# A change to a kernel

A Trainium2 kernel in raw Bass. Each change is traced through the code before it is run; then its result is given, and at the end why.

## The inputs

From the reference program:

~~~python
D_MODEL = 1024
BATCH = 1
SEQ = 1024
DEPTH = 1
DEC_BATCH = 8
DEC_SEQ = 1
PAST_LEN = 1024
PAGE_SIZE = 128
D_MIX = D_MODEL
RET_HEADS = 4
RET_DK = 128
RET_DV = 128
RET_QK_WIDTH = RET_HEADS * RET_DK
RET_WIDTH = RET_HEADS * RET_DV
RET_CHUNK = 128
ROPE_BASE = 10000.0
SWA_Q_HEADS = 8
SWA_KV_HEADS = 2
SWA_HD = 64
SWA_GROUP = SWA_Q_HEADS // SWA_KV_HEADS
SWA_WIDTH = SWA_Q_HEADS * SWA_HD
SWA_KV_WIDTH = SWA_KV_HEADS * SWA_HD
WINDOW = 128
SWA_BLOCK = WINDOW
IN_WIDTHS = (RET_QK_WIDTH, RET_QK_WIDTH, RET_WIDTH, RET_WIDTH, SWA_WIDTH, SWA_KV_WIDTH, SWA_KV_WIDTH)
D_IN = sum(IN_WIDTHS)
IN_SPLITS = tuple(int(v) for v in np.cumsum(IN_WIDTHS)[:-1])
PEER_HEADS = 8
PEER_N_KEYS = 128
PEER_N_EXPERTS = PEER_N_KEYS * PEER_N_KEYS
PEER_D_QUERY = 256
PEER_D_HALF = PEER_D_QUERY // 2
PEER_TOPK = 16
PEER_BLOCK = 128
RMS_EPS = 1e-6
kernel_name = "hymba_retention_swa_sink_peer_step"
_drawn_inputs = setup_inputs
def setup_inputs(seed: int = 0) -> dict:
    key = jax.random.key(seed)
    ks = jax.random.split(key, 15)
    f = jnp.float32
    nrm = lambda k, shp, sc: jax.random.normal(k, shp, f) * sc
    return {
        "x_prompt": nrm(ks[0], (BATCH, SEQ, D_MODEL), 1.0),
        "x_sample": nrm(ks[1], (DEC_BATCH, DEC_SEQ, D_MODEL), 1.0),
        "state_ret": nrm(ks[2], (DEC_BATCH, RET_HEADS, RET_DK, RET_DV), 1.0),
        "cache_swa_k": nrm(ks[3], (DEC_BATCH, WINDOW, SWA_KV_HEADS, SWA_HD), 1.0),
        "cache_swa_v": nrm(ks[4], (DEC_BATCH, WINDOW, SWA_KV_HEADS, SWA_HD), 1.0),
        "norm1_g": 1.0 + nrm(ks[5], (D_MODEL,), 0.02),
        "w_in": nrm(ks[6], (D_MODEL, D_IN), D_MODEL ** -0.5),
        "swa_sinks": nrm(ks[7], (SWA_Q_HEADS,), 0.5),
        "w_out": nrm(ks[8], (D_MIX, D_MODEL), D_MIX ** -0.5),
        "norm2_g": 1.0 + nrm(ks[9], (D_MODEL,), 0.02),
        "peer_w_q": nrm(ks[10], (D_MODEL, PEER_HEADS * PEER_D_QUERY), D_MODEL ** -0.5),
        "peer_sub_keys": nrm(ks[11], (PEER_HEADS, 2, PEER_N_KEYS, PEER_D_HALF), PEER_D_HALF ** -0.5),
        "peer_u": nrm(ks[12], (PEER_N_EXPERTS, D_MODEL), D_MODEL ** -0.5),
        "peer_v": nrm(ks[13], (PEER_N_EXPERTS, D_MODEL), PEER_HEADS ** -0.5),
        "final_g": 1.0 + nrm(ks[14], (D_MODEL,), 0.02),
    }
def setup_inputs(seed=0):
    import zlib
    import numpy as np
    out = dict(_drawn_inputs(seed))
    spreads = {}
    factors = {'swa_sinks': 30.469, 'final_g': 8.122}
    for name, (base, spread) in spreads.items():
        noise = np.random.default_rng([zlib.crc32(name.encode()), seed]).standard_normal(out[name].shape)
        drawn = base * np.exp(spread * noise) if base else spread * noise
        out[name] = __import__('jax').numpy.asarray(drawn.astype(out[name].dtype))
    for name, factor in factors.items():
        out[name] = (out[name] * factor).astype(out[name].dtype)
    return out
~~~

## The kernel

This version passes the check below. Parts that the changes do not touch are left out, as marked.

~~~python
from contextlib import ExitStack
import numpy as np
import concourse.bass as bass
from concourse import mybir
F32 = mybir.dt.float32
U32 = mybir.dt.uint32
ALU = mybir.AluOpType
ACT = mybir.ActivationFunctionType
AX = mybir.AxisListType.X
P = 128
D = 1024
KC = D // P
SEQ = 1024
NB = SEQ // P
NS = 8
NTOK = SEQ + NS
SPAD = 32
RH, HD = 4, 128
QH, KVH, SD = 8, 2, 64
GRP = QH // KVH
D_IN = 4 * RH * HD + QH * SD + 2 * KVH * SD
C_Q, C_K, C_V, C_G = 0, 512, 1024, 1536
# ... lines 23 to 26 left out
PH, TK, NK = 8, 16, 128
# ... lines 28 to 31 left out
RING = 8
ROWW = 2 * D
HP = P // 2
# ... lines 35 to 59 left out
S_SCALE = SD ** -0.5
# ... lines 61 to 65 left out
class Steps:
    def __init__(self, eng, sem):
        self.eng, self.sem, self.n = eng, sem, 0
    def did(self, ins):
        self.n += 1
        ins.then_inc(self.sem, 1)
    def sync(self):
        self.eng.wait_ge(self.sem, self.n)
# ... lines 74 to 84 left out
    gap, at = divmod(q - EARLY, HALFWAY - EARLY)
# ... lines 86 to 99 left out
    eng.nop(nofuse=True)
def build(nc, A, out):
    ctx = ExitStack()
    with ctx:
        def sb(name, shape, dt=F32):
            return ctx.enter_context(nc.sbuf_tensor(name, shape, dt))
        def sem(name):
            return ctx.enter_context(nc.semaphore(name))
        ring = sb("ring", [P, RING * ROWW])
        keyw = sb("keyw", [P, KC, NSC])
        wo = sb("wo", [P, KC, D])
        columns = sb("columns", [P, D_IN + 512])
        work = sb("work", [P, 2 * D])
# ... lines 113 to 116 left out
        gfb = sb("gfb", [P, D])
# ... lines 118 to 122 left out
        ident = sb("ident", [P, P])
# ... lines 124 to 134 left out
        qsT, proj = columns[:, 0:512], columns[:, 512:]
        ps = ctx.enter_context(nc.psum_tensor("ps", [P, 8, 512], F32))
        acc = ps[:, 0:2, :].rearrange("p a b -> p (a b)")
        quarter = [ps[g * SPAD:g * SPAD + NS, 0, 0:256] for g in range(4)]
        F = [ps[:, 2 + i, :] for i in range(6)]
        SA, SB = F[5], F[4]
# ... lines 141 to 144 left out
        row_u = [ring[:, r * ROWW:r * ROWW + D] for r in range(RING)]
# ... lines 146 to 149 left out
        at = [0]
# ... lines 151 to 155 left out
        hs1, hs2, fs1, fs2 = cols(1), cols(1), cols(1), cols(1)
        ssum, srec = cols(8), cols(8)
        dot, gel = cols(RING), cols(RING)
# ... lines 159 to 169 left out
        wof = wo[:].rearrange("p k n -> p (k n)")
# ... lines 171 to 174 left out
        part = space(ring[:, RING // 2 * ROWW:RING * ROWW])
        w_resting = [part(KC * LW) for _ in RESTING]
        wbuf.append(ring[:, RING // 2 * ROWW:RING // 2 * ROWW + KC * CW])
        x_spare = [part(D) for _ in range(2)]
        wo_first = by_k(ring[:, RING // 2 * ROWW:RING * ROWW])
        token_places = [h, xlo, xhi, *x_spare]
        place_of, use_of = [0, 1, 2, 3, 4, 1, 2, 3, 4], [1, 1, 1, 1, 1, 2, 2, 2, 2]
        swp = [h, proj]
        part = space(wof)
# ... lines 184 to 188 left out
        part = space(wof)
        xT_late = part(4 * D + KC * SPAD)
        stg_late = [part(LW) for _ in range(STG - 3)] + stg_wide
        w_late = [part(KC * LW) for _ in range(2)]
        part = space(wof)
        projs, ropes = part(D_IN), part(256)
        quarters = wof[:, KC * D - D_IN:]
        sT, ss, sr, pts, osT = part(96), part(64), part(P), part(64), part(32)
        prod = part(512)[0:NS, :]
        kw, vw, kwT = part(D).rearrange("p (s c) -> p s c", s=NS), part(D).rearrange("p (s c) -> p s c", s=NS), part(D)
        late_at = D_IN + 256 + 96 + 64 + P + 64 + 32 + 512
# ... lines 200 to 205 stand in the diff
            return tiles[:, n * D + k * P:n * D + (k + 1) * P]
        def of_sample(tiles, k):
            return tiles[:, 4 * D + k * SPAD:4 * D + (k + 1) * SPAD]
# ... lines 209 to 232 left out
        ld_wo, ld_wo_first = sem("ld_wo"), sem("ld_wo_first")
        ld_xT, ret_taken = sem("ld_xT"), sem("ret_taken")
        keyw_mm, keyw_out = sem("keyw_mm"), sem("keyw_out")
        root_in, root_out = sem("root_in"), sem("root_out")
# ... lines 237 to 251 left out
        mixT_mm, mixT_out, o_mm, x2_ready = sem("mixT_mm"), sem("mixT_out"), sem("o_mm"), sem("x2_ready")
        x2T_mm, x2T_out, sc_mm, sc_out = sem("x2T_mm"), sem("x2T_out"), sem("sc_mm"), sem("sc_out")
        best_shift, best_exp, topk_done = sem("best_shift"), sem("best_exp"), sem("topk_done")
        idx_taken, acc_out = sem("idx_taken"), sem("acc_out")
        gates_taken, x2_swapped, x2_taken = sem("gates_taken"), sem("x2_swapped"), sem("x2_taken")
        moved = [sem("moved0"), sem("moved1")]
        ld_row = [sem(f"ld_row{r}") for r in range(RING)]
        dots, gelus, diags, used = sem("dots"), sem("gelus"), sem("diags"), sem("used")
        residual_in, y_ready, st_y = sem("residual_in"), sem("y_ready"), sem("st_y")
        st_misc, st_state = sem("st_misc"), sem("st_state")
        sm = {n: sem("smp_" + n) for n in (
# ... lines 263 to 269 stand in the diff
        x_p = A["x_prompt"].rearrange("a t d -> (a t) d")
        x_s = A["x_sample"].rearrange("a t d -> (a t) d")
        y_p = out[0].rearrange("a t d -> (a t) d")
        y_s = out[1].rearrange("a t d -> (a t) d")
        N_CONST = 9 + NS
        block = ctx.enter_context(nc.Block())
        def rows_of(vector, n):
            return vector.rearrange("(a n) -> a n", a=1).to_broadcast([P, n])
        @block.sync
        def _(sp):
            def load_x(n):
                if n >= 5:
                    sp.wait_ge(counted, n - 3)
                elif n >= 3:
# ... lines 284 to 286 left out
            def load_w(c):
                if c >= 3:
                    sp.wait_ge(pj_mm, c - 2)
                if c == 0:
                    sp.dma_start(wbuf[0][:, 0:KC * LW], A["w_in"][0]).then_inc(ld_w_half, 16)
                    sp.dma_start(wbuf[0][:, KC * LW:], A["w_in"][1]).then_inc(ld_w[0], 16)
                    return
                sp.dma_start(wbuf[c % 3].rearrange("p (a f) -> p a f", a=2),
                             A["w_in"][2 * c:2 * c + 2].rearrange("a p f -> p a f")).then_inc(ld_w[c % 3], 16)
            def load_wqT(n):
# ... lines 297 to 300 left out
                sp.dma_start(wqT[n % 4], A["wqT"][n]).then_inc(ld_wq[n % 4], 16)
            def load_late(l):
# ... lines 303 to 309 left out
                sp.dma_start(buf, A["w_in"][l % LCH]).then_inc(landed, 16)
# ... lines 311 to 318 left out
            def late_loads():
# ... lines 320 to 323 left out
                for part_ in range(2):
# ... lines 325 to 327 left out
                    sp.dma_start(xT_late[:, 0:4 * D].rearrange("p (n f) -> p n f", n=4),
                                 A["xT"][4:8].rearrange("n p f -> p n f")).then_inc(ld_xT, 16)
                    sp.dma_start(xT_late[:, 4 * D:], A["xT_sample"]).then_inc(ld_xT, 16)
# ... lines 331 to 338 left out
            def sample():
# ... lines 340 to 343 left out
                sp.dma_start(ropes[0:NS, :], A["c_rope"][SEQ:NTOK, :]).then_inc(sm["columns"], 16)
                sp.dma_start(kw, A["cache_swa_k"]).then_inc(sm["kw"], 16)
                yield SAMPLE_AT + 9
                sp.wait_ge(sm["merged"], 3)
                sp.dma_start(proj_rows[SEQ:NTOK, C_KS:D_IN], projs[0:NS, C_KS:D_IN]).then_inc(sm["own_kv"], 16)
                sp.dma_start(vw, A["cache_swa_v"]).then_inc(sm["vw"], 16)
# ... lines 350 to 353 left out
                yield SAMPLE_AT + 14
# ... lines 355 to 361 left out
                yield SAMPLE_AT + 20
# ... lines 363 to 365 left out
                sp.dma_start(out[7], vw).then_inc(st_misc, 16)
                yield SAMPLE_AT + 47
                sp.wait_ge(sm["ov"], 1)
# ... lines 369 to 375 stand in the diff
                sp.wait_ge(topk_done, b * 2 + (half + 1))
                sp.dma_start(stage[HP:P, half, 0], moving[0:HP, half]).then_inc(moved[half], 16)
                sp.dma_start(stage[0:HP, half, 1], moving[HP:P, half]).then_inc(moved[half], 16)
            def load_early_columns(b):
# ... lines 380 to 382 left out
                sp.dma_start(columns[:, 512 - ROPE:512 + C_V], proj_d[b * P:(b + 1) * P, 0:EARLY_COLUMNS]
                             ).then_inc(ld_proj, 16)
            def load_columns(b):
                sp.dma_start(columns[:, 512 + C_V:], proj_d[b * P:(b + 1) * P, EARLY_COLUMNS:]).then_inc(ld_rest, 16)
# ... lines 387 to 389 left out
            def load_wo(b):
# ... lines 391 to 393 left out
                elif b == 2:
                    sp.wait_ge(pj_mm, NCH + HALFWAY)
                    late_stored(HALFWAY)
                elif b == 3:
                    sp.wait_ge(pj_mm, NCH + len(PIECES))
                    late_stored(len(PIECES))
                else:
                    sp.wait_ge(st_state, 16)
                sp.dma_start(wof, A["w_out"]).then_inc(ld_wo, 16)
            def store_y(b):
                sp.wait_ge(y_ready, b + 1)
                sp.dma_start(y_p[b * P:(b + 1) * P, :], xT).then_inc(st_y, 16)
            sp.dma_start(xT_first, A["xT"][0]).then_inc(ld_xT_first, 16)
            sp.dma_start(g1c, A["norm1_g"].rearrange("(k p) -> p k", p=P), allow_slow_non_contiguous=True).then_inc(ld_g1, 16)
# ... lines 408 to 411 left out
            for dst, src in [(ident[:], A["c_ident"]), (fold[:], A["c_fold"])]:
                sp.dma_start(dst, src).then_inc(ld_first, 16)
            loads = [(rope, A["c_rope"][0:P, :]), (qdec, A["c_qdec"]), (kdec, A["c_kdec"]),
                     (dmaskT[:].rearrange("p h m -> p (h m)"), A["c_dmaskT"]), (wmask[:], A["c_wmask"]),
                     (mask0, A["c_wmask0"]), (sinkb, rows_of(A["swa_sinks"], QH)), (iota16, A["c_iota"]),
                     (merge, A["c_merge"])]
            loads += [(sinks64[s * QH:(s + 1) * QH, :], A["swa_sinks"].rearrange("(q a) -> q a", a=1))
# ... lines 419 to 423 left out
            sp.dma_start(skT, A["sub_keysT"]).then_inc(ld_skT, 16)
            sp.dma_start(xT_early.rearrange("p (n f) -> p n f", n=3), A["xT"][1:4].rearrange("n p f -> p n f")
# ... lines 426 to 429 left out
            sp.dma_start(wo_first.rearrange("p k n -> p (k n)"), A["w_out"]).then_inc(ld_wo_first, 16)
# ... lines 431 to 437 left out
            sp.dma_start(proj_d[P:SEQ, 0:ROPE], A["c_rope"][P:SEQ, :]).then_inc(st_rope, 16)
# ... lines 439 to 480 left out
            sp.wait_ge(st_y, 16 * NB)
            sp.wait_ge(residual_in, NB)
            sp.dma_start(h[0:NS, :], x_s).then_inc(ld_res, 16)
            sp.wait_ge(mixs_ready, NB)
# ... lines 485 to 495 stand in the diff
            def fetch(r, experts):
                nc.gpsimd.indirect_dma_start(row[r], None, A["peer_uv"],
# ... lines 498 to 501 left out
            for b in range(NB):
                for half in range(2):
# ... lines 504 to 506 left out
                    for unit in range(half * SLOTS // 2, (half + 1) * SLOTS // 2):
                        if b == 0 and unit == RING // 2:
# ... lines 509 to 511 left out
                        fetch(unit % RING, idxg[:, half, unit % 2, unit // 2 % HPAIRS:unit // 2 % HPAIRS + 1])
            pool.wait_ge(sm["idx8"], 1)
            for hd in range(PH):
# ... lines 515 to 517 left out
        def _(pe):
            def T(o, i, n=P):
                return nc.tensor.transpose(o, i, ident[0:n, 0:n])
# ... lines 521 to 580 left out
            def sample():
# ... lines 582 to 610 left out
                for s in range(NS):
                    for j in range(KVH):
                        o = (SA[:, 128:160], SB[:, 0:32])[j]
# ... lines 614 to 617 left out
                yield SAMPLE_AT + 29
                pe.wait_ge(sm["s_out"], 1)
                T(SA[0:64, 160:288], ss).then_inc(sm["sr"], 1)
                yield SAMPLE_AT + 41
                pe.wait_ge(sm["p"], 1)
                T(SA[:, 288:352], sr[0:64, :], 64).then_inc(sm["pT"], 1)
                yield SAMPLE_AT + 46
# ... lines 625 to 628 left out
                for s in range(NS):
                    for j in range(KVH):
                        for half in range(2):
                            mm = nc.tensor.matmul(ov[half * SD:(half + 1) * SD, 2 * j:2 * j + 2, s],
# ... lines 633 to 673 stand in the diff
                t.then_inc(qkT_mm, 1)
                yield 15
                pe.wait_ge(qkT_out, b + 1)
                for hh in range(RH):
                    mm = nc.tensor.matmul(F[0][:, hh * P:(hh + 1) * P], xT[:, 512 + hh * P:512 + (hh + 1) * P],
# ... lines 679 to 683 left out
                for j in range(4):
                    T(F[2][:, j * P:(j + 1) * P], proj[:, C_QS + j * P:C_QS + (j + 1) * P])
                T(F[3][:, 0:P], proj[:, C_KS:C_VS]).then_inc(qsT_mm, 1)
                yield 19
                for hh in range(RH):
                    nc.tensor.matmul(F[1][:, hh * P:(hh + 1) * P], xT[:, hh * P:(hh + 1) * P], state[:, hh, :],
                                     start=True, stop=True)
# ... lines 691 to 698 stand in the diff
                mm.then_inc(kv_mm, 1)
                mixed[0] = b + 1
                yield 20
# ... lines 702 to 705 left out
                for hh in range(RH):
                    mm = nc.tensor.matmul(F[0][:, hh * P:(hh + 1) * P], x2[:, hh * P:(hh + 1) * P],
                                          proj[:, C_V + hh * P:C_V + (hh + 1) * P], start=True, stop=True)
# ... lines 709 to 712 left out
                for j in range(KVH):
# ... lines 714 to 717 left out
                    for q in range(8):
                        t = T(heads_of(j)[q // 4][:, q % 4 * P:(q % 4 + 1) * P], swp[j][:, q * P:(q + 1) * P])
# ... lines 720 to 741 left out
            def picking(b, rows, at):
                yield at
                if rows == P:
                    pe.wait_ge(mixT_out, b + 1)
# ... lines 746 to 778 left out
                if rows == P:
                    yield at + 44
                    pe.wait_ge(sc_out, b * 2 + 1)
# ... lines 782 to 800 left out
            def add_pair(b, p):
                pe.wait_ge(diags, b * PAIRS + (p + 1))
# ... lines 803 to 833 left out
            for b in range(NB):
# ... lines 835 to 837 left out
                for p in range(PAIRS):
# ... lines 839 to 842 left out
                    sample_due = advance(sample_, sample_due, b * TICKS + tick)
                    if b == NB - 1 and p == SPREAD_PAIR:
                        due = advance(steps, due, NB * TICKS)
# ... lines 846 to 853 stand in the diff
                for r in (2 * p, 2 * p + 1):
                    for g in range(4):
# ... lines 856 to 861 stand in the diff
            def copy(o, i, **kw_):
                return nc.scalar.activation(o, i, ACT.Copy, **kw_)
            roots = Steps(act, root_in)
            sample_roots = Steps(act, sm["root_in"])
            def root(o, of=roots, out_=root_out):
                of.n += 1
                of.sync()
                nc.scalar.activation(o, o, ACT.Sqrt).then_inc(out_, 1)
            def first_out(c):
                act.wait_ge(pj_mm, c + 1)
                copy(proj[:, c * CW:(c + 1) * CW], F[c % BANKS][:, 0:CW], scale=tok_root[:, 0:1]).then_inc(pj_out, 1)
            def late_out(q):
                act.wait_ge(pj_mm, NCH + q + 1)
                if q >= STG:
                    act.nop(nofuse=True)
                    act.wait_ge(st_pj[q % STG], 16 * (q // STG))
                if q == 0:
                    act.nop(nofuse=True)
# ... lines 880 to 882 left out
                copy(late_stage(q), F[4 + q % 2][:, 0:LW], **scale).then_inc(pj_out, 1)
# ... lines 884 to 895 left out
            def sample():
# ... lines 897 to 904 left out
                copy(sT, SA[:, 0:96]).then_inc(sm["qT_out"], 1)
                act.wait_ge(sm["kwT"], 1)
                copy(kwT[:, 0:512], SB).then_inc(sm["kwT_out"], 1)
                nc.scalar.activation(projs[0:NS, C_G:C_G + 512], projs[0:NS, C_G:C_G + 512], ACT.Silu
                                     ).then_inc(sm["silu_out"], 1)
                yield SAMPLE_AT + 22
                act.wait_ge(sm["kwT"], 2)
                copy(kwT[:, 512:1024], SB).then_inc(sm["kwT_out"], 1)
                yield SAMPLE_AT + 27
                act.wait_ge(sm["s"], 1)
                sv = ss.rearrange("p (s j i) -> p j s i", s=NS, j=KVH)
                for j in range(KVH):
                    src = (SA[:, 128:160], SB[:, 0:32])[j]
                    ins = copy(sv[:, j], src.rearrange("p (s i) -> p s i", s=NS), scale=S_SCALE)
                ins.then_inc(sm["s_out"], 1)
                yield SAMPLE_AT + 36
                act.wait_ge(sm["nmax"], 1)
                nc.scalar.activation(sr[0:64, :], sr[0:64, :], ACT.Exp, bias=n64[0:64, :],
                                     accum_out=r64[0:64, :])
                nc.scalar.activation(e64[0:64, :], sinks64[0:64, :], ACT.Exp, bias=n64[0:64, :]
                                     ).then_inc(sm["exp"], 1)
                yield SAMPLE_AT + 44
                act.wait_ge(sm["pT"], 1)
                copy(pts, SA[:, 288:352]).then_inc(sm["pT_out"], 1)
# ... lines 929 to 940 stand in the diff
                yield 15
                act.wait_ge(qkT_mm, b + 1)
# ... lines 943 to 947 left out
                me.did(copy(kTb[:, P:2 * P], F[3][:, 0:P]))
                copy(qsT[:], F[2]).then_inc(qsT_out, 1)
                yield 24
                act.wait_ge(ret_mm, b + 1)
                nc.scalar.activation(x2[:, 0:512], proj[:, C_G:C_G + 512], ACT.Silu).then_inc(silu_ready, 1)
                for j in range(KVH):
                    yield 26 + 6 * j
                    act.wait_ge(sw_nmax, b * 2 + (j + 1))
                    for q in range(GRP):
                        of = swp[j][:, q * 256:(q + 1) * 256]
                        me.did(nc.scalar.activation(of, of, ACT.Exp, bias=nmx[:, j * GRP + q:j * GRP + q + 1],
                                                    accum_out=rs[:, j * GRP + q:j * GRP + q + 1]))
                    own = es[:, j * GRP:(j + 1) * GRP]
                    nc.scalar.activation(own, own, ACT.Exp).then_inc(sw_exp, 1)
                    if j == 0:
                        yield 28
                        root(rstd)
                    yield 31 + 6 * j
                    act.wait_ge(pT_mm, b * 2 + (j + 1))
                    for n in range(2):
                        ins = copy(swp[j][:, n * 512:(n + 1) * 512], heads_of(j)[n])
                    ins.then_inc(pT_out, 1)
# ... lines 970 to 974 left out
                copy(xT, FF(0, 2)).then_inc(mixT_out, 1)
            def picking(b, rows, at):
# ... lines 977 to 988 left out
                for half in range(2):
                    yield at + 29 + half * 16 if b else at + 26 + half * 11
                    act.wait_ge(sc_mm, b * 4 + (2 * half + 2))
                    copy(proj[0:rows, half * D:(half + 1) * D], FF(2 * half, 2 + 2 * half)[0:rows, :]
                         ).then_inc(sc_out, 1)
# ... lines 994 to 1017 left out
            def weigh(b, p):
# ... lines 1019 to 1022 left out
                for side in range(2):
                    ins = copy(row_u[r + side][:, 0:HP], gdiag[:, p % 2 * 2 + side], scale=gel[:, r + side:r + side + 1])
                ins.then_inc(diags, 1)
# ... lines 1026 to 1029 left out
            def begin(b):
                take_gates(b, 0)
                gate_diagonals(0)
            def sum_out(b):
                act.wait_ge(x2_taken, b + 2)
                act.nop(nofuse=True)
                act.wait_ge(used, b * SLOTS + (SLOTS + RING))
# ... lines 1037 to 1051 left out
            for b in range(NB):
                begin(b)
                if b:
                    sum_out(b - 1)
                for p in range(PAIRS):
                    tick = 2 * p + 1
                    weigh(b, p)
                    if b and p == 1:
                        root(fs2)
# ... lines 1061 to 1066 left out
            act.nop(nofuse=True)
            act.wait_ge(used, NB * SLOTS + RING)
            copy(xT, acc).then_inc(acc_out, 1)
            root(fs2)
# ... lines 1071 to 1077 stand in the diff
            tt = nc.vector.tensor_tensor
            stt = nc.vector.scalar_tensor_tensor
            ts = nc.vector.tensor_scalar
            def tell(sem_, n=1):
                v.nop(nofuse=True).then_inc(sem_, n)
# ... lines 1083 to 1087 left out
            tell(zeroed, 1)
            tell(st_y, 16)
            tell(used, RING)
            tell(keyw_out, 2)
            sample_roots = Steps(v, sm["root_out"])
            def root_begin(o, i, scale, into=root_in):
                ts(o, i, scale, EPS, ALU.mult, ALU.add).then_inc(into, 1)
# ... lines 1095 to 1099 left out
            def root(o, i, scale):
                root_begin(o, i, scale)
                root_end(o)
# ... lines 1103 to 1139 left out
            def rotate(rows, pj, rp, temp):
# ... lines 1141 to 1152 left out
                for half, (a, b_, op) in enumerate(((0, 1, ALU.subtract), (2, 3, ALU.add))):
# ... lines 1154 to 1156 left out
            def gated_norm(rows, pj, o, sq, silu, sums, root_, silu_sem, count, done, at=0, between=(), into=root_in, of=roots):
                ov = o.rearrange("p (h e) -> p h e", h=RH)
                me.did(tt(sq, o, o, ALU.mult))
                me.sync()
                yield at
                me.did(nc.vector.tensor_reduce(sums[0:rows, :], sq.rearrange("p (h e) -> p h e", h=RH), AX, ALU.add))
                me.sync()
                root_begin(root_[0:rows, :], sums[0:rows, :], 1.0 / HD, into)
                yield at + 2
                yield from between
                yield at + 5
                root_end(root_[0:rows, :], of)
                me.did(tt(ov, ov, root_[0:rows, :].rearrange("p (h a) -> p h a", a=1).to_broadcast([rows, RH, HD]),
                          ALU.mult))
                yield at + 6
                v.wait_ge(silu_sem, count)
# ... lines 1173 to 1178 stand in the diff
                v.nop(nofuse=True)
                v.wait_ge(sm["merged"], 3)
                whole(rotate(NS, projs, ropes, rope_tmp))
                me.did(tt(prod, projs[0:NS, C_Q:C_Q + 512], projs[0:NS, C_K:C_K + 512], ALU.mult))
                me.sync()
                me.did(nc.vector.tensor_reduce(qk[0:NS, :], prod.rearrange("p (h e) -> p h e", h=RH), AX,
                                               ALU.add))
                me.sync()
                tell(sm["roped"])
                yield SAMPLE_AT + 33
# ... lines 1189 to 1195 left out
                ts(n64[0:64, :], m64[0:64, :], -1.0, None, ALU.mult).then_inc(sm["nmax"], 1)
                yield SAMPLE_AT + 39
                v.wait_ge(sm["exp"], 1)
                me.did(tt(m64[0:64, :], r64[0:64, :], e64[0:64, :], ALU.add))
                me.sync()
                me.did(nc.vector.reciprocal(m64[0:64, :], m64[0:64, :]))
# ... lines 1202 to 1212 stand in the diff
                              STEP_DECAY[hh], None, ALU.mult))
                me.sync()
                for hh in range(RH):
                    me.did(stt(o_s[:, hh * P:(hh + 1) * P], projs[0:NS, C_V + hh * P:C_V + (hh + 1) * P],
# ... lines 1217 to 1232 stand in the diff
                yield 8
                if first:
                    v.wait_ge(ld_const, 16 * N_CONST)
                    v.nop(nofuse=True)
                    v.wait_ge(pj_out, 3)
                else:
                    v.wait_ge(st_y, b * 16)
                    v.nop(nofuse=True)
                    v.wait_ge(ld_proj, b * 16)
                    v.nop(nofuse=True)
                yield from rotate(P, proj, rope, work)
                tell(roped)
                yield 12
                tt(x2[:, 512:1024].rearrange("p (h e) -> p h e", h=RH),
                   proj[:, C_K:C_K + 512].rearrange("p (h e) -> p h e", h=RH),
                   kdec.rearrange("p (h a) -> p h a", a=1).to_broadcast([P, RH, HD]), ALU.mult).then_inc(kd_ready, 1)
                yield 18
                v.wait_ge(st_mm, b + 1)
                tt(x2[:, 0:512], F[0], dmaskT[:].rearrange("p h m -> p (h m)"), ALU.mult).then_inc(stm_ready, 1)
# ... lines 1252 to 1254 left out
                me.did(tt(o.rearrange("p (h e) -> p h e", h=RH), F[1].rearrange("p (h e) -> p h e", h=RH),
                          qdec.rearrange("p (h a) -> p h a", a=1).to_broadcast([P, RH, HD]), ALU.mult))
# ... lines 1257 to 1286 left out
            def sliding(b, j, mask):
# ... lines 1288 to 1302 left out
                ts(nmx[:, of], mx[:, of], -1.0, None, ALU.mult).then_inc(sw_nmax, 1)
# ... lines 1304 to 1349 left out
            def choose(b, half, rows, at):
# ... lines 1351 to 1359 left out
                tt(g3, b3, b3[:, :, 0:1].to_broadcast([rows, HH, TK]), ALU.subtract).then_inc(best_shift, 1)
# ... lines 1361 to 1363 left out
            def number(b, half, rows, at):
# ... lines 1365 to 1392 left out
                if rows < P:
                    tt(g3, g3, srec[0:rows, 0:HH].rearrange("p (h a) -> p h a", a=1).to_broadcast([rows, HH, TK]),
                       ALU.mult).then_inc(topk_done, 1)
# ... lines 1396 to 1401 left out
                for side in range(2):
                    tok = slice(side * HP, (side + 1) * HP)
                    for which, to in ((side, stage[tok, half, side]), (1 - side, moving[tok, half])):
                        heads = slice(which * 2, which * 2 + 2)
                        nc.vector.tensor_copy(to[:, 0].bitcast(U32), num[tok, which * HPAIRS:(which + 1) * HPAIRS])
                        ins = tt(to[:, 1].rearrange("p (h k) -> p h k", h=2), g3[tok, heads],
                                 srec[tok, heads].rearrange("p (h a) -> p h a", a=1).to_broadcast([HP, 2, TK]), ALU.mult)
                ins.then_inc(topk_done, 1)
# ... lines 1410 to 1415 left out
            def picking(b, rows, at):
# ... lines 1417 to 1432 left out
                stt(xv, hv, hs2[0:rows, :], g2b[0:rows, :], ALU.mult, ALU.mult).then_inc(x2_ready, 1)
                for half in range(2):
                    begin = at + TOPK_AT + half * HALF_TICKS
# ... lines 1436 to 1458 left out
            def expert_dot(b, unit):
                r = unit % RING
                v.wait_ge(ld_row[r], b * (ROUNDS * 16) + (unit // RING * 16 + 16))
                ins = stt(row_u[r], row_u[r], 1.0, (xlo, xhi)[unit % 2][:], ALU.mult, ALU.mult,
                          accum_out=dot[:, r:r + 1])
                if unit % 2:
                    ins.then_inc(dots, 1)
# ... lines 1466 to 1470 left out
            def block_out_end():
                root_end(fs2)
                stt(xT, xT, fs2, gfb[:], ALU.mult, ALU.mult).then_inc(y_ready, 1)
# ... lines 1474 to 1490 left out
            for b in range(NB):
                take_over(b)
                for unit in range(SLOTS):
# ... lines 1494 to 1505 left out
                    if b == NB - 1 and unit == 2 * SPREAD_PAIR + 8:
                        v.wait_ge(sm["rowsx"], 1)
                        pick = qsT[:, P:2 * P]
                        both = proj[:, 0:2 * P]
                        for n in range(2):
                            me.did(tt(both[:, n * P:(n + 1) * P], F[2][:, n * P:(n + 1) * P], pick, ALU.mult))
                        me.sync()
                        me.did(nc.vector.tensor_reduce(proj[:, 256:256 + 2 * PH],
                                                       both.rearrange("p (n k) -> p n k", k=TK), AX, ALU.add))
                        me.sync()
                        nc.vector.tensor_copy(idx8[:], proj[:, 256:256 + PH]).then_inc(sm["idx8"], 1)
            xr = xlo[:]
            v.wait_ge(dots, NB * PAIRS)
            v.nop(nofuse=True)
            me.did(nc.vector.tensor_copy(xr, FF(0, 2)))
            me.sync()
# ... lines 1522 to 1548 stand in the diff
HALF_TICKS = 26
LATER_PACE = 1.3
LAST_AT = 10
SECOND_AT = PICK_AT + TOPK_AT + HALF_TICKS
SPREAD_PAIR = 48
_INS = ["x_prompt", "x_sample", "state_ret", "cache_swa_k", "cache_swa_v", "norm1_g", "swa_sinks", "w_out",
        "norm2_g", "final_g"]
_OUTS = [(1, SEQ, D), (NS, 1, D), (1, RH, HD, HD), (1, P, KVH, SD), (1, P, KVH, SD), (HD, NS, RH, HD),
         (P, NS, KVH * SD), (P, NS, KVH * SD)]
def constants():
# ... lines 1559 to 1570 left out
    pick = np.tile(t[:, None] % TK == np.arange(TK)[None, :], (1, PH))
    out = {
# ... lines 1573 to 1575 left out
        "c_dmaskT": dmask.reshape(P, RH * P),
        "c_qdec": np.exp((t[:, None] + 1.0) * LOG_DECAY[None, :]),
        "c_kdec": np.exp((P - 1.0 - t[:, None]) * LOG_DECAY[None, :]),
        "c_iota": np.tile(np.arange(TK), (P, 1)),
# ... lines 1580 to 1585 stand in the diff
    }
    return {k: np.ascontiguousarray(v.astype(f)) for k, v in out.items()}
def kernel(**inputs):
    import concourse.bacc as _bacc
    from concourse.bass_utils import run_bass_kernel_spmd as _run
# ... lines 1591 to 1598 left out
    arrays["xT_sample"] = np.zeros((P, KC, SPAD), np.float32)
    arrays["xT_sample"][:, :, 0:NS] = np.asarray(inputs["x_sample"]).reshape(NS, KC, P).transpose(2, 1, 0)
    arrays["xT_sample"] = arrays["xT_sample"].reshape(P, KC * SPAD)
# ... lines 1602 to 1620 left out
~~~

## The check

Each version is built for the chip and then run in the instruction-level simulator with its race detector on. The run must end, and the outputs must be finite and agree with the reference within bounds. A version can fail by a data race, a semaphore race, a deadlock, NaN or inf, wrong values, a read of memory that it has not written, or a refusal by the build. The simulator fills memory that was never written with NaN and refuses most reads of bytes that still belong to an earlier tile. The race detector takes semaphore waits and drains, with what follows from them, as order. Queue order serves between TensorE's matmuls and transposes, except in the row-tile case below; on another engine it does not order a compute instruction's write after an earlier compute instruction's read, whatever the distance. It also counts as data races, when nothing orders them, two engines on one PSUM bank and 32-partition quadrant, reads included; two matmuls from different row tiles of one tiling mode into one bank and quadrant; and two Pool instructions in which different Q7 cores both read or both write the same 16 partitions, the cores being counted from each operand's start partition. A wait on an engine's compute instruction covers its earlier compute instructions. Most reads of SBUF or PSUM bytes last written under another tensor's name are refused, padding included.

## Change 1, to the kernel above

~~~diff
--- before.py
+++ after.py
@@ -200,6 +200,7 @@
         st_s = wof[:, late_at:late_at + 4 * D].rearrange("p (s h e) -> p s h e", s=NS, h=RH)
         rope_tmp = wof[:, late_at + 2 * D:late_at + 4 * D]
         sel8, o_s = projs[:, C_Q:C_Q + D], projs[0:NS, C_QS:C_QS + 512]
+        same, gf_quarters = wof[:, 0:P], wof[:, P:P + 256]
         def token_rows(n):
             return NS if n == NB else P
         def of_tile(tiles, n, k):
@@ -263,7 +264,7 @@
             "kw", "vw", "sel", "qT", "qT_out", "kwT", "kwT_out", "s", "s_out", "sr", "nmax", "exp", "p", "pT",
             "pT_out", "qS", "qS_out", "qSn", "mixr", "mixT", "mixT_out", "vb", "vb_used", "st", "spread", "idx8",
             "rowsx", "roped", "columns", "silu_out", "ov", "st_in", "quarters", "merge_mm", "merged", "own_kv",
-            "root_in", "root_out")}
+            "root_in", "root_out", "last_sel", "last_sq", "last_sum")}
         proj_d = nc.dram_tensor("proj_scratch", [NTOK, ROPE + D_IN], F32).ap()
         proj_rows = proj_d[:, ROPE:]
         quarters_d = nc.dram_tensor("quarters_scratch", [P, D_IN], F32).ap()
@@ -369,7 +370,7 @@
                 sp.wait_ge(st_misc, 64)
                 sp.dma_start(st_s, A["state_ret"]).then_inc(sm["st_in"], 16)
                 sp.dma_start(sel8[0:NS, :], A["c_sel8"]).then_inc(sm["st_in"], 16)
-                yield SAMPLE_AT + 91
+                yield SAMPLE_AT + 83
                 sp.wait_ge(sm["st"], 1)
                 sp.dma_start(out[5], st_s).then_inc(st_state, 16)
             def move_picks(b, half):
@@ -485,11 +486,19 @@
             sp.dma_start(out[2][0].rearrange("h d e -> d h e"), state[:]).then_inc(st_misc, 16)
             sp.dma_start(qsT[0:NS, 0:P], A["c_spread"]).then_inc(sm["sel"], 16)
             sp.dma_start(qsT[:, P:2 * P + NS], A["c_pick"]).then_inc(sm["sel"], 16)
+            sp.wait_ge(x2_taken, NB)
+            sp.wait_ge(sc_out, NB * 2 + 2)
+            sp.dma_start(same, A["c_same"]).then_inc(sm["last_sel"], 16)
+            for g in range(4):
+                sp.dma_start(gf_quarters[g * SPAD:(g + 1) * SPAD, :],
+                             A["final_g"][g * 256:(g + 1) * 256].rearrange("(a n) -> a n", a=1).to_broadcast([SPAD, 256])
+                             ).then_inc(sm["last_sel"], 16)
             sp.wait_ge(y_ready, NB)
             sp.dma_start(y_p[(NB - 1) * P:NB * P, :], xT).then_inc(st_y, 16)
             sp.wait_ge(y_ready, NB + 1)
-            sp.dma_start(y_s, work[0:NS, 0:D]).then_inc(st_y, 16)
-            sp.wait_ge(st_y, 16 * (NB + 2))
+            for g in range(4):
+                sp.dma_start(y_s[:, g * 256:(g + 1) * 256], work[g * SPAD:g * SPAD + NS, 0:256]).then_inc(st_y, 16)
+            sp.wait_ge(st_y, 16 * (NB + 5))
             sp.wait_ge(st_misc, 80)
         @block.gpsimd
         def _(pool):
@@ -633,41 +642,41 @@
                                                   vw[:, s, j * SD:(j + 1) * SD], pv[:, s, j, :, half],
                                                   start=True, stop=True)
                 mm.then_inc(sm["ov"], 1)
-                yield SAMPLE_AT + 54
-                pe.wait_ge(sm["st_in"], 32)
                 for hh in range(RH):
+                    yield SAMPLE_AT + 54 + 2 * hh
+                    if hh == 0:
+                        pe.wait_ge(sm["st_in"], 32)
                     for s in range(NS):
                         mm = nc.tensor.matmul(SA[:, 96 + hh * NS + s:97 + hh * NS + s], st_s[:, s, hh, :],
                                               sT[:, hh * NS + s:hh * NS + s + 1], start=True, stop=True)
                 mm.then_inc(sm["qS"], 1)
-                yield SAMPLE_AT + 59
-                pe.wait_ge(sm["qS_out"], 1)
-                for hh in range(RH):
-                    t = T(SB[0:NS, hh * P:(hh + 1) * P], osT[:, hh * NS:(hh + 1) * NS])
-                t.then_inc(sm["qSn"], 1)
-                yield SAMPLE_AT + 71
+                yield SAMPLE_AT + 62
+                pe.wait_ge(sc_out, 8)
+                pe.wait_ge(x2_taken, 4)
+                for s in range(NS):
+                    if s:
+                        yield SAMPLE_AT + 62 + 2 * s
+                    if s == 2:
+                        pe.wait_ge(sm["qS_out"], 1)
+                        for hh in range(RH):
+                            t = T(SB[0:NS, hh * P:(hh + 1) * P], osT[:, hh * NS:(hh + 1) * NS])
+                        t.then_inc(sm["qSn"], 1)
+                    if s >= 4:
+                        pe.wait_ge(sm["vb_used"], s - 3)
+                    nc.tensor.matmul(F[s % 4], sel8[0:NS, s * P:(s + 1) * P], projs[0:NS, C_V:C_V + 512],
+                                     start=True, stop=True).then_inc(sm["vb"], 1)
+                yield SAMPLE_AT + 78
                 pe.wait_ge(sm["mixr"], 1)
                 for hh in range(RH):
                     t = T(SA[:, 384 + hh * NS:384 + (hh + 1) * NS],
                           projs[0:NS, C_MIX + hh * P:C_MIX + (hh + 1) * P], NS)
                 t.then_inc(sm["mixT"], 1)
-                yield SAMPLE_AT + 76
-                pe.wait_ge(sm["mixT_out"], 2)
-                pe.wait_ge(sc_out, 8)
-                pe.wait_ge(x2_taken, 4)
-                for s in range(NS):
-                    if s == 6:
-                        yield SAMPLE_AT + 82
-                    if s >= 6:
-                        pe.wait_ge(sm["vb_used"], s - 5)
-                    nc.tensor.matmul(F[(s + 4) % 6], sel8[0:NS, s * P:(s + 1) * P], projs[0:NS, C_V:C_V + 512],
-                                     start=True, stop=True).then_inc(sm["vb"], 1)
             def mixing(b):
                 yield 13
                 if b:
                     pe.wait_ge(x2_taken, b)
                 if b == 4:
-                    pe.wait_ge(sm["vb_used"], NS - 2)
+                    pe.wait_ge(sm["vb_used"], NS)
                 pe.wait_ge(roped, b + 1)
                 for j in range(8):
                     t = T(FF(0, 2)[:, j * P:(j + 1) * P], proj[:, j * P:(j + 1) * P])
@@ -691,8 +700,6 @@
                 pe.wait_ge(kd_ready, b + 1)
                 if 1 <= b < 4:
                     pe.wait_ge(pj_out, NCH + late_done[0])
-                elif b == 4:
-                    pe.wait_ge(sm["vb_used"], NS)
                 for hh in range(RH):
                     mm = nc.tensor.matmul(F[4][:, hh * P:(hh + 1) * P], x2[:, 512 + hh * P:512 + (hh + 1) * P],
                                           proj[:, C_V + hh * P:C_V + (hh + 1) * P], start=True, stop=True)
@@ -846,8 +853,8 @@
                         spread_samples()
             pe.wait_ge(acc_out, NB)
             for g in range(4):
-                mm = nc.tensor.matmul(quarter[g], ident[0:NS, 0:NS], h[0:NS, g * 256:(g + 1) * 256],
-                                      start=True, stop=False, skip_group_check=True)
+                mm = nc.tensor.matmul(ps[g * SPAD:(g + 1) * SPAD, 0, 0:256], ident[0:NS, 0:SPAD],
+                                      h[0:NS, g * 256:(g + 1) * 256], start=True, stop=False, skip_group_check=True)
             mm.then_inc(residual_in, 1)
             for p in range(RING // 2):
                 pe.wait_ge(diags, NB * PAIRS + p + 1)
@@ -856,6 +863,9 @@
                         mm = nc.tensor.matmul(quarter[g], row_u[r][:, 0:NS], row_v[r][:, g * 256:(g + 1) * 256],
                                               start=False, stop=(r == RING - 1), skip_group_check=True)
                     mm.then_inc(used, 1)
+            pe.wait_ge(sm["last_sel"], 16 * 5)
+            pe.wait_ge(sm["last_sq"], 1)
+            nc.tensor.matmul(F[0][:, 0:1], same, fs1, start=True, stop=True).then_inc(sm["last_sum"], 1)
         @block.scalar
         def _(act):
             me = Steps(act, act_steps)
@@ -929,12 +939,12 @@
                 yield SAMPLE_AT + 47
                 act.wait_ge(sm["ov"], 1)
                 copy(mixTs[:, 32:64], SA[:, 352:384]).then_inc(sm["mixT_out"], 1)
-                yield SAMPLE_AT + 57
+                yield SAMPLE_AT + 62
                 act.wait_ge(sm["qS"], 1)
                 copy(osT, SA[:, 96:128]).then_inc(sm["qS_out"], 1)
-                yield SAMPLE_AT + 65
+                yield SAMPLE_AT + 72
                 root(rstds[0:NS, :], sample_roots, sm["root_out"])
-                yield SAMPLE_AT + 73
+                yield SAMPLE_AT + 80
                 act.wait_ge(sm["mixT"], 1)
                 copy(mixTs[:, 0:32], SA[:, 384:416]).then_inc(sm["mixT_out"], 1)
             def mixing(b):
@@ -1071,7 +1081,7 @@
             for p in range(RING // 2):
                 act.wait_ge(dots, NB * PAIRS + (p + 1))
                 nc.scalar.activation(gel[:, 2 * p:2 * p + 2], dot[:, 2 * p:2 * p + 2], ACT.Gelu).then_inc(gelus, 1)
-            root(fs2[0:NS, :])
+            root(fs2)
         @block.vector
         def _(v):
             me, roots = Steps(v, dve_steps), Steps(v, root_out)
@@ -1173,6 +1183,16 @@
                 v.nop(nofuse=True)
                 me.sync()
                 tt(pj[0:rows, C_MIX:C_MIX + 512], o, silu, ALU.mult).then_inc(done, 1)
+            def updates(begin, end, at):
+                for s in range(begin, end):
+                    yield SAMPLE_AT + at + (s - begin)
+                    v.wait_ge(sm["vb"], s + 1)
+                    for hh in range(RH):
+                        me.did(stt(st_s[:, s, hh, :], F[s % 4][:, hh * P:(hh + 1) * P],
+                                   sT[:, 32 + hh * NS + s:33 + hh * NS + s], st_s[:, s, hh, :],
+                                   ALU.mult, ALU.add))
+                    me.sync()
+                    tell(sm["vb_used"])
             def sample():
                 yield SAMPLE_AT + 12
                 v.wait_ge(sm["columns"], 16)
@@ -1202,11 +1222,13 @@
                 me.sync()
                 ts(sp64, sp64, m64[0:64, :], None, ALU.mult).then_inc(sm["p"], 1)
                 for hh in range(RH):
-                    yield SAMPLE_AT + 59 + hh // 2
+                    yield SAMPLE_AT + 62 + hh // 2
                     if hh == 0:
                         v.wait_ge(sm["qS"], 1)
                     me.did(ts(st_s[:, :, hh, :], st_s[:, :, hh, :], STEP_DECAY[hh], None, ALU.mult))
-                yield SAMPLE_AT + 62
+                me.sync()
+                yield from updates(0, 2, 65)
+                yield SAMPLE_AT + 69
                 v.wait_ge(sm["qSn"], 1)
                 for hh in range(RH):
                     me.did(ts(prod[:, hh * P:(hh + 1) * P], SB[0:NS, hh * P:(hh + 1) * P],
@@ -1217,16 +1239,8 @@
                                qk[0:NS, hh:hh + 1], prod[:, hh * P:(hh + 1) * P], ALU.mult, ALU.add))
                 me.sync()
                 yield from gated_norm(NS, projs, o_s, prod, projs[0:NS, C_G:C_G + 512], ssqs, rstds, sm["silu_out"], 1,
-                                      sm["mixr"], SAMPLE_AT + 63, (), sm["root_in"], sample_roots)
-                for s in range(NS):
-                    yield SAMPLE_AT + 78 + s
-                    v.wait_ge(sm["vb"], s + 1)
-                    for hh in range(RH):
-                        me.did(stt(st_s[:, s, hh, :], F[(s + 4) % 6][:, hh * P:(hh + 1) * P],
-                                   sT[:, 32 + hh * NS + s:33 + hh * NS + s], st_s[:, s, hh, :],
-                                   ALU.mult, ALU.add))
-                    me.sync()
-                    tell(sm["vb_used"])
+                                      sm["mixr"], SAMPLE_AT + 70, updates(2, 4, 72), sm["root_in"], sample_roots)
+                yield from updates(4, NS, 77)
                 tell(sm["st"])
             def mixing(b, mask):
                 first = b == 0
@@ -1522,27 +1536,32 @@
             block_out_begin(NB - 1)
             block_out_end()
             v.wait_ge(sm["idx8"], 1)
+            own = qsT[:, 2 * P:2 * P + NS]
+            def sample_diagonals(p):
+                v.wait_ge(gelus, p + 1)
+                for r in (2 * p, 2 * p + 1):
+                    ins = ts(row_u[r][:, 0:NS], own, gel[:, r:r + 1], proj[:, 256 + PH + r:257 + PH + r],
+                             ALU.mult, ALU.mult)
+                ins.then_inc(diags, 1)
             for p in range(RING // 2):
                 for r in (2 * p, 2 * p + 1):
                     v.wait_ge(ld_row[r], NB * ROUNDS * 16 + 16)
                     ins = stt(row_u[r], row_u[r], 1.0, xr, ALU.mult, ALU.mult, accum_out=dot[:, r:r + 1])
                 ins.then_inc(dots, 1)
-            own = qsT[:, 2 * P:2 * P + NS]
-            for p in range(RING // 2):
-                v.wait_ge(gelus, p + 1)
-                for r in (2 * p, 2 * p + 1):
-                    ins = ts(row_u[r][:, 0:NS], own, gel[:, r:r + 1], proj[:, 256 + PH + r:257 + PH + r],
-                             ALU.mult, ALU.mult)
-                ins.then_inc(diags, 1)
+                if p:
+                    sample_diagonals(p - 1)
+            sample_diagonals(RING // 2 - 1)
             v.wait_ge(used, NB * SLOTS + 2 * RING)
-            ys = work[0:NS, 0:D]
-            for g in range(4):
-                me.did(nc.vector.tensor_copy(ys[:, g * 256:(g + 1) * 256], quarter[g]))
+            ys, sums = work[:, 0:256], F[0][:, 0:1]
+            v.wait_ge(sm["last_sel"], 16 * 5)
+            v.nop(nofuse=True)
+            me.did(nc.vector.tensor_copy(ys, ps[:, 0, 0:256]))
             me.sync()
-            me.did(stt(row_u[0][0:NS, :], ys, 1.0, ys, ALU.mult, ALU.mult, accum_out=fs1[0:NS, :]))
-            me.sync()
-            root(fs2[0:NS, :], fs1[0:NS, :], 1.0 / D)
-            stt(ys, ys, fs2[0:NS, :], gfb[0:NS, :], ALU.mult, ALU.mult).then_inc(y_ready, 1)
+            stt(row_u[0][:, 0:256], ys, 1.0, ys, ALU.mult, ALU.mult, accum_out=fs1).then_inc(sm["last_sq"], 1)
+            v.wait_ge(sm["last_sum"], 1)
+            v.nop(nofuse=True)
+            root(fs2, sums, 1.0 / D)
+            stt(ys, ys, fs2, gf_quarters, ALU.mult, ALU.mult).then_inc(y_ready, 1)
 SAMPLE_AT = 2 * TICKS + 57 + SKEW
 PICK_AT = 47
 TOPK_AT = 31
@@ -1580,6 +1599,7 @@
         "c_wmask": np.concatenate([prev, cur], 1),
         "c_wmask0": np.concatenate([np.full((P, P), MASKED), cur], 1),
         "c_merge": (t[:, None] % SPAD == s8[None, :]),
+        "c_same": (t[:, None] % SPAD == t[None, :] % SPAD),
         "c_sel8": np.repeat(np.eye(NS), P, axis=1),
         "c_spread": (s8[:, None] == p16[None, :]),
         "c_pick": np.concatenate([pick, p16[:, None] == s8[None, :]], 1),
~~~

### Trace

1. The diff, in its order.
 - `same` and `gf_quarters` name `wof[:, 0:P]` and `wof[:, P:P+256]`.
 - Semaphores `last_sel`, `last_sq`, `last_sum`.
 - SP: the `st` wait moves from tick +91 to +83. Five constant DMAs are added. The sample result is stored in four DMAs, and the final `st_y` bound becomes 16*(NB+5).
 - PE sample: qS is spread over +54..+60. The vb matmuls start at +62 in F[0..3] (banks 2..5), with the qSn transposes inside at s == 2. mixT moves to +78 and the `mixT_out` wait goes.
 - PE `mixing(4)`: waits `vb_used` NS at tick 13; the later wait is dropped.
 - PE tail: the residual matmul writes 32 partitions per quadrant, then one matmul with `same`.
 - ACT: ticks move, and the last root covers 128 partitions.
 - DVE: `updates` runs in three parts. Dots and diagonals interleave, and the last norm works on [128, 256].
 - Host: constant `c_same`, [128, 128].

2. Are wo's bytes free for the five DMAs? SP waits `x2_taken` NB and `sc_out` NB*2+2 = 18. ACT increments `sc_out` twice per picking: 16 for eight blocks and 2 for the sample rows. The 18th follows the sample score matmuls, which follow the output projection that reads wo. TensorE completes matmuls in program order, so those reads are over, and so is the w_out load they waited for. Each DMA adds 16 and both readers wait for 80, the complete total. Bytes and tensor name agree.

3. Can those waits block SP for ever? `qsT` and `x_s` are issued before them. `x2_taken` NB follows `take_over(NB-1)`, and the sample picking comes within the last block's steps; no printed line there needs `y_ready`. SP then reaches the y stores.

4. PSUM tail. For g = 0..3, `ident[0:NS, 0:SPAD]` is K=8, M=32, with `h[0:NS, ...]` as K=8, N=256. Rows 0..7 of the quadrant get `h`'s rows and rows 8..31 get zeros. Each `start=True` covers its own quadrant, so no partial sum is lost. The accumulating matmuls write rows 0..7 only. DVE waits `used` NB*SLOTS+2*RING before reading all 128 partitions of bank 0, so every element is written and finite.

5. The last norm. After the copy and `me.sync()`, stt squares ys into `row_u[0][:, 0:256]`; PE's reads of that row ended with `used`. fs1 receives one partial sum per partition. PE waits `last_sq`, then computes `same.T @ fs1` into F[0], bank 2. Partition m receives the sum over k with k % 32 == m % 32, four quarter sums for one token. Bank 2's last printed DVE read is the xr copy, synced before the dots. DVE waits `last_sum` before reading. Idle rows give sqrt(EPS), not zero. fs2's earlier reader `stt(xT, ...)` is covered by the later `me.sync()`. Values hold.

6. Store. `work[g*32:g*32+8, 0:256]` goes to columns g*256 onward. `st_y` totals 16 initially, 16*NB for blocks and 64 for samples, which is 16*(NB+5). The count agrees.

7. The dot loop. At p=1, dots for rows 2 and 3 go out, then diagonals for rows 0 and 1 after `gelus` 1. ACT gives that after `dots` NB*PAIRS+1, already sent. The last call, p=3, needs `gelus` 4 after the fourth dots increment. The write into `row_u[r][:, 0:NS]` is ordered after stt by dots and gelus. No cycle.

8. vb slots. s=0..3 use F[0..3]; s=4 reuses F[0] after `vb_used` 1, s=5 after 2, s=6 after 3, s=7 after 4. DVE's `updates` reads F[s % 4] after `vb` s+1, syncs, then tells. Slot 4 is therefore rewritten only after update 0 finished. `sel8` is covered by `st_in` 32, the full sum of its two DMAs.

9. Order inside the sample. PE: vb 1 at +62, vb 2 at +64, qSn and vb 3 at +66, vb 4 at +68, vb 5 at +70, vb 8 at +76. DVE: scaling at +62..63, updates 0,1 at +65,66, qSn at +69, root_begin at +70, updates 2,3 at +72,73, root_end at +75, updates 4..7 at +77..80. ACT: qS copy at +62, root at +72. PE's `vb_used` 1 at +70 needs DVE's +65, and `vb_used` 4 at +76 needs +73. DVE's root_end needs ACT's +72, which needs +70. Among these steps the graph is acyclic.

10. Do the updates damage the norm? They write st_s; the norm uses prod, o_s, ssqs and rstds. `sel8` covers projs 0..1023 and vb reads C_V. The former order wrote C_MIX before every vb read, so C_MIX cannot overlap sel8 or V if that version gives right values. The scaling is followed by `me.sync()` before update 0.

11. The removed `mixT_out` wait. ACT reads SA (bank 7) at +80. Does PE write bank 7 before that ends? The remaining vb outputs are banks 2..5. The mixing(4) transposes at 13 go to FF(0,2). Later mixing work waits `qkT_out`, incremented by ACT at its tick 15, after the sample copy if the ticks order as planned; a wait covers ACT's earlier instructions. SB's DVE read at +69 precedes `kd_ready`, which PE awaits before writing F[4]. Both banks appear ordered.

12. The earlier vb start carries `pe.wait_ge(x2_taken, 4)`. Can DVE reach `vb` 1 before it has given `x2_taken` 4? With `SAMPLE_AT = 2*TICKS + 57 + SKEW`, PE waits at 2*TICKS+119+SKEW and DVE at 2*TICKS+122+SKEW. `x2_taken` 4 appears to belong to `take_over(3)`, at 3*TICKS on DVE. If TICKS is 128, a SKEW below about 6 would put DVE's wait on vb ahead of its own increment, a cycle. Before the change these waits stood at 133+SKEW and 135+SKEW, past the boundary. The definitions of SKEW and TICKS and the body of `take_over` are left out.

13. Does a printed line bound SKEW? Previously vb went out at 133+SKEW, before mixing(4)'s wait at 128+13. If block steps are not shifted, SKEW is at most about 8; if they are shifted by SKEW too, which the form of `SAMPLE_AT` suggests, there is no such bound. From SKEW = 9 both new waits lie past the boundary; for 6..8 PE would stall just before it, and the ring of 8 rows lets DVE finish units up to 127 once pair 59 is added. The cycle is not shown by the printed lines.

14. mixing(4) at 13 waits `vb_used` 8. PE's last vb is at +76, the tick of the old first group, and DVE's last update at +80 is earlier than the old +85. SP's +83 follows +80. This boundary keeps its margin.

15. Weighing. Tail arithmetic, store counts, bank reuse and constants close. The riskiest new access is the vb matmul into F[0..3] at +62, guarded against races by `sc_out` 8, `x2_taken` 4 and `vb_used`. Its only danger is a hang through the unseen SKEW, which the printed lines do not establish. The forecast is a pass, with deadlock as the main alternative.

Verdict before the run: it passes the check (chance of passing: 71 in 100).

### Result

The version failed with a data race.

~~~text
RaceCondition: Single-core race (core 0)
WRITE(wo) without proper synchronization with prior op READ(wo) which is PE instruction #2709, but this WRITE is only synchronized with PE instructions through #2704. The current op is SDMA packets on HWDGE queue of SP (qSPDynamicHW) engines 0,1,2,3,4,5,6,7,8,9,10,11,12,13,14,15 (#289 on engine 0).
Prior Instruction I-9307 :  PE Matmult wait:S[smp_mixr]>=1 out=[dt.float32@ps_set+3968:[[4096, 128], [1, 8]]] in=[dt.float32@ident_set:[[128, 8], [1, 8]], dt.float32@wo_set+1536:[[8192, 8], [1, 128]]] start_tensor_calc=True stop_tensor_calc=True is_transpose=True tile_size=(32, 128) tile_position=(0, 0) 
Current Instruction I-635 :  SP DMACopy wait:S[st_state]>=16 out=[dt.float32@wo_set:[[8192, 128], [1, 8192]]] in=[dt.float32@in_w_out_set:[[8192, 128], [1, 8192]]] queue=qSPDynamicHW mode=Copy oob_is_err=True cce_op=AluOpType.bypass single_packet=False ant_dge_precooked=True  update:S[ld_wo]+=16
~~~

## Trying a fix

The write is SP's `sp.dma_start(wof, A["w_out"])` in the last branch of `load_wo`, after `st_state` 16. The read, PE #2709, is a sample `mixT` transpose of `projs`, which lies in `wof`. `st_state` follows `sm["st"]`, which DVE gives after update 8, and that update waits only `vb` 8. The change moves the transposes from before all vb matmuls to +78, after vb 8. The old chain covered them; the new one ends in front of them, in line with the message's #2704. Step 14 compared ticks, which give no order. A repair must order the reload after the last transpose. `sm["mixT"]` 1 is incremented by exactly that one. Waiting for it in `load_wo` keeps the early vb schedule and does not hold the state store.

~~~diff
--- before.py
+++ after.py
@@ -401,4 +401,5 @@
                 else:
                     sp.wait_ge(st_state, 16)
+                    sp.wait_ge(sm["mixT"], 1)
                 sp.dma_start(wof, A["w_out"]).then_inc(ld_wo, 16)
             def store_y(b):
~~~

The count is one increment, never reset in the printed lines. Covering the fourth transpose covers the earlier three. The transposes need only `mixr`, which comes from DVE and ACT and not from this reload, so no cycle appears. Other readers of `wof` in the sample work still end before `st`. The remaining risk is a second fault hidden behind this one, in the removed `mixT_out` wait or the rewritten tail, neither yet shown clean. Chance of passing: 83 in 100.

The patched version passed the check.

The run confirms that waiting `sm["mixT"]` 1 before the reload orders it behind the transposes; the patched version was not run on a chip. This cures the fault and keeps the earlier vb schedule, giving up only a reload that overlaps the transposes. SP's sample, before the `out[5]` store, would also do. The forecast's "need only `mixr`" is too narrow: PE issues them behind vb 8, which waits `vb_used` 4. Its sentence that the other readers of `wof` "still end before `st`" is not right for the `out[5]` store: that store reads `st_s` after `st`, and the wait for `st_state` 16 covers it.

## Why change 1 failed

The rule that decides the case comes from the check: between engines only waits and drains, with what follows from them, give order. The Trainium skill's overview agrees: the engines run independently, and unsynchronized access to the same memory is a real hazard.

Before the change, PE issued the transposes ahead of every vb matmul, so the chain from vb to `st_state` covered their reads.

On a chip the load could overwrite C_MIX before PE reads it. The state store's latency makes that unlikely in practice, but nothing forbids it (not run).

The trace in hindsight. Step 11 stopped short. It took up "The removed `mixT_out` wait" and asked only whether banks 7 and 6 could be overwritten. It never asked who next overwrites the transposes' input, `projs` in `wof`. Step 2 checked wo against the five constant DMAs but not against `load_wo`.

The printed code pointed to the fault for a reader who walks back from the else branch of `load_wo`: `st_state`, `st`, `updates(4, NS, 77)` and `vb`, with nothing from `mixT`. The lines that call `load_wo` are left out, so it is the message that confirms that no other wait covered the reads.

Step 14's "This boundary keeps its margin" holds for `mixing(4)`, since DVE's last update moved from +85 to +80. But the step compares ticks only, and ticks place instructions without ordering their completion across engines. The gap from DVE's last update to SP's `st` wait fell from 6 ticks (+85 to +91) to 3 (+80 to +83).

Step 15 is false where it says of the vb matmuls that "Its only danger is a hang": issuing them ahead of the transposes opened the race on wo, and the forecast of a pass rested on that. The hang feared in steps 12 and 13 did not occur: the patched version keeps those waits and ran to the end.

To carry over. When reads on one engine are moved behind the instruction whose completion chain released their buffer, walk back from the next overwrite of the source bytes as well as of the destination, and check that its waits still cover the moved reads.
